# A change to a kernel

A Trainium2 kernel in raw Bass. Each change is traced through the code before it is run; then its result is given, and at the end why.

## The inputs

From the reference program:

~~~python
D_MODEL = 1024
BATCH = 1
SEQ = 512
DEPTH = 1
CHUNK = 64
D_MIX = D_MODEL
D_A = D_MIX // 2
D_B = D_MIX - D_A
H_A = 8
DH_A = D_A // H_A
H_B = 8
DH_B = D_B // H_B
SGU_BLOCK = 128
Q_BLOCK = 128
D_FF = 2816
N_SUB = 3
OFF_Z_A = 0
OFF_Q = 2 * D_A
OFF_K = OFF_Q + D_B
OFF_V = OFF_K + D_B
OFF_F = OFF_V + D_B
N_IN = OFF_F + H_B
EPS = 1e-6
NEG_INF = -1e30
_first_inputs = first_inputs
_narrow_inputs = first_inputs
D_MIX_2 = D_MODEL
D_RWKV = D_MIX_2 // 2
D_CONV = D_MIX_2 - D_RWKV
HEAD_SIZE = 64
N_HEADS = D_RWKV // HEAD_SIZE
LORA_W = 64
LORA_A = 64
LORA_G = 128
CONV_WIDTH = 31
D_SHIFT = 3 * D_RWKV + LORA_W + LORA_A + LORA_G
D_IN = D_SHIFT + 2 * D_CONV
RMS_EPS = 1e-6
GN_EPS = 64e-5
LN_EPS = 1e-5
DECAY_SCALE = math.exp(-0.5)
_first_inputs_2 = second_inputs
_narrow_inputs_2 = second_inputs
DEPTH_3 = 2
ROPE_THETA = 10000.0
A_HEADS = D_MODEL // 128
A_HEAD_DIM = 64
D_A_3 = A_HEADS * A_HEAD_DIM
IDX_HEADS = 8
IDX_DIM = 32
TOPK_MAX = 256
B_HEADS = D_MODEL // 256
def setup_inputs(seed=0):
    out = dict(first_inputs(seed))
    for name, value in second_inputs(seed + 1).items():
        if name != "x":
            out[name + "_2"] = value
    for name, value in third_inputs(seed + 2).items():
        if name != "x":
            out[name + "_3"] = value
    return out
def setup_inputs(seed=0):
    import zlib
    import numpy as np
    out = dict(_drawn_inputs(seed))
    spreads = {}
    factors = {'ffn1_norm_post_2': 2.754,
     'g_mix_3': 8.0,
     'lam_q1_3': 8.0,
     'lam_k1_3': 8.0,
     'lam_q2_3': 8.0,
     'lam_k2_3': 8.0,
     'g_subln_3': 25.296,
     'g_ffn_3': 8.0,
     'g_final_3': 8.881}
    for name, (base, spread) in spreads.items():
        noise = np.random.default_rng([zlib.crc32(name.encode()), seed]).standard_normal(out[name].shape)
        drawn = base * np.exp(spread * noise) if base else spread * noise
        out[name] = jnp.asarray(drawn.astype(out[name].dtype))
    for name, factor in factors.items():
        out[name] = (out[name] * factor).astype(out[name].dtype)
    return out
~~~

## The kernel

This version passes the check below. Parts that the changes do not touch are left out, as marked.

~~~python
from contextlib import ExitStack
import numpy as np
import concourse.bass as bass
from concourse import mybir
F32 = mybir.dt.float32
F32R = mybir.dt.float32r
BF16 = mybir.dt.bfloat16
ACT = mybir.ActivationFunctionType
ALU = mybir.AluOpType
AX = mybir.AxisListType.X
P = 128
S = 512
D = 1024
KD = D // P
# ... lines 15 to 23 left out
ADA_FIRST = KD
ADA_WEIGHED = (4, 5, 6)
# ... lines 26 to 77 left out
def build_program(nc, T, plan):
# ... lines 79 to 82 left out
    with ctx:
# ... lines 84 to 98 left out
        PV = sb("PV", [P, T["pv"].shape[1]])
# ... lines 100 to 132 left out
        for s_, sub_ in enumerate(plan["subs"]):
# ... lines 134 to 149 left out
        first_loaded = [sem(f"first_loaded{n}") for n in range(ADA_FIRST)]
# ... lines 151 to 153 left out
        ada_used, cv_read, cv_ready, sc_ready = sem("ada_used"), sem("cv_read"), sem("cv_ready"), sem("sc_ready")
        params = sem("params")
# ... lines 156 to 166 left out
        def ada_raw(a):
            n = a % ADA_SLOTS
            return (G if ADA_FIRST > a >= ADA_SLOTS else E)[:, 4 * n:4 * n + 4, :].rearrange("p a b -> p (a b)")
        def ada_unit(a):
            return ada_raw(a).rearrange("p (o k c) -> p o k c", o=2, c=P)
        def ada_arrives(eng, a, i=0):
            if a < ADA_FIRST:
                eng.wait_ge(first_loaded[a], 16)
            else:
                n = a - ADA_FIRST
# ... lines 177 to 186 left out
        for s_, sub_ in enumerate(SUBS_):
# ... lines 188 to 237 left out
        def turn_plan(pairs, beside):
# ... lines 239 to 244 left out
            last = {n: max(x for x, y in enumerate(turns) if y[1] == n) for n in range(len(pairs))}
# ... lines 246 to 248 left out
        def pe_attention(pe, t, pairs, before_scores=lambda n: None, before_turns=lambda: None, beside={}, add=None,
# ... lines 250 to 256 left out
            def additions(pair, x, i):
                added = pair["added"](x, i)
                for a, (left, right, c0) in enumerate(added):
# ... lines 260 to 307 left out
            def attend(n):
# ... lines 309 to 316 left out
                for a, b in enumerate((0, 1, 3, 2)):
# ... lines 318 to 448 left out
        def pe_token_unit(pe, t, h, w, u, banks, free=lambda i: None, order=range(NT)):
            h["unit_arrives"](w + u)
            wh, wl = (x.rearrange("p (k c) -> p k c", k=4) for x in PLACE[w + u])
            for n, i in enumerate(order):
# ... lines 453 to 463 left out
        def act_token_blocks(act, t, used, evacuate, order=range(NT)):
            tokens = t.add("tokens", TOKEN_BLOCKS) - TOKEN_BLOCKS
            for n, i in enumerate(order):
# ... lines 467 to 553 left out
        def act_mix1(act, t, sub, h):
# ... lines 555 to 605 left out
            def between(n):
                if n == -1:
                    h["rsqrt"](4, bank=PM[BANK_O])
# ... lines 609 to 614 left out
            h["rsqrt"](4, bank=PM[1])
            h["high"](Y, order=K_ORDER["mix1"], part=(4, 5, 6, 7))
        def dve_mix1(dve, t, sub, h):
# ... lines 618 to 658 left out
            split(w + 11)
            for m in range(4):
                dve.wait_ge(sgu_done, m + 1)
                ya = YA1[:, m, :].rearrange("p (n i) -> p n i", n=NT)
                bias = SGB[:, m * P:(m + 1) * P].unsqueeze(1).to_broadcast([P, NT, P])
                chain(nc.vector.tensor_tensor(ya, PM[(13 + m) % 8][:].rearrange("p (n i) -> p n i", n=NT), bias, ALU.add))
                nc.vector.tensor_tensor(YA1[:, m, :], YA1[:, m, :], U1[:, m, :], ALU.mult).then_inc(ya_ready, 1)
            t.add("w", 11)
            t.add("proj", 21)
            dve.wait_ge(ya_ready, 4)
            lo = h["low"](Y, order=K_ORDER["mix1"])
            def gated(n):
                if n == 3:
                    split(w + 12)
                if n in (1, 2):
                    for m in (2 * n - 2, 2 * n - 1):
                        nc.vector.scalar_tensor_tensor(Y[:, m, :], YA1[:, m, :], col("gnorm_a", m), R[:], ALU.mult, ALU.mult)\
                            .then_inc(t_ready, 1)
                if n == 4:
                    lo(2)
                    lo(3)
            dve_attention(dve, t, pairs_fox(), chain, between=gated, weighed=lambda n: n == 0 and h["rsqrt"](4, bank=PM[BANK_O]))
            lo(0)
            lo(1)
            h["rsqrt"](4, bank=PM[1])
            for m in range(4):
                nc.vector.scalar_tensor_tensor(Y[:, 4 + m, :], YB1[:, m, :], col("gnorm_b", m), R[:], ALU.mult, ALU.mult)\
                    .then_inc(t_ready, 1)
                if m >= 1:
                    lo(3 + m)
            lo(7)
        kinds_ = [sub_["kind"] for sub_ in plan["subs"]]
        QA3, KA3, VA3 = E[:, 0:4, :], E[:, 4:8, :], E[:, 8:12, :]
        QB3, KB3, VB3 = A[:, 0:4, :], A[:, 4:8, :], A[:, 12:16, :]
        PB3 = [[x[:, 0:3, :].rearrange("p a s -> p (a s)") for x in (E[:, 12:16, :], A[:, 16:19, :])], two_halves(G[:, 0:5, :])]
        IQ3, IK3, OB3 = A[:, 16:18, :], A[:, 18, :], G[:, 12:16, :]
        SC3 = A[:, 19:22, :].rearrange("p a s -> p (a s)")
        SC_AT = {1: 0, 2: 256, 3: 640}
        ROPE = {64: (G[:, 16, :], G[:, 17, :]), 32: (G[:, 18, :], G[:, 19, :])}
        TURN3 = [G[:, 20, :], G[:, 21, :], R0[:]]
        SIN3 = [V[:], R[:]]
        MK3 = G[:, 22:24, :].rearrange("p a s -> p (a s)").bitcast(BF16)
        W3 = sb("W3", [P, NT, 8])
        M8 = sb("M8", [P, 8])
        GLU_LAST = sb("GLU_LAST", [P, S + 30])
        LAM = sb("LAM", [P, 8])
        IW3 = A[0:8, 19, :]
        SWAP = [(i + 16) % 32 for i in range(32)]
        m3_loads, swapped, roped = (sem(n) for n in ("m3_loads", "swapped", "roped"))
        iw_turned, iw_taken = sem("iw_turned"), sem("iw_taken")
        sub_y, sub_root, sub_spread = sem("sub_y"), sem("sub_root"), sem("sub_spread")
        cos_done, sin_done = sem("cos_done"), sem("sin_done")
        sub_squared, sub_summed, sub_read, sub_r0 = (sem(n) for n in ("sub_squared", "sub_summed", "sub_read", "sub_r0"))
        dots_done, dots_read, weighed, keys_taken = (sem(n) for n in ("dots_done", "dots_read", "weighed", "keys_taken"))
        lam_in, lam_sum, lam_exp = sem("lam_in"), sem("lam_sum"), sem("lam_exp")
        TOPK = 128
        MARK = -3.0e38
        LAM_INIT = [0.8 - 0.6 * float(np.exp(-0.3 * layer)) for layer in range(2)]
        N_PROJ3 = 28
        ROPED = [(0, 0, 32, IK3)] + [(1, c, 32, IQ3[:, c, :]) for c in range(2)]
        for first_unit, x_ in ((2, QA3), (8, QB3), (4, KA3), (10, KB3)):
            for m_ in range(4):
                ROPED.append((first_unit + m_ // 2, m_ % 2, 64, x_[:, m_, :]))
# ... lines 722 to 729 stand in the diff
        TOKENS3 = {6: (VA3, 0), 7: (VA3, 1), 12: (VB3, 0), 13: (VB3, 1)}
        def turns_of(u):
            return [(n, r) for n, r in enumerate(ROPED) if r[0] == u]
        AUX3 = [("lambda", 0), ("weights", 0)]
        for u_ in range(1, U3):
            for c_ in (0, 1):
                AUX3 += [("dots", d) for d in DOTS_AFTER.get((u_, c_), [])]
        BANK3 = {key: 6 + n % 2 for n, key in enumerate(AUX3)}
        PROJ3, n_ = {}, 0
        for u_ in range(U3):
            k_ = {0: 2, 6: 0, 7: 4, 12: 0, 13: 4}.get(u_, 2)
            PROJ3[u_] = list(range(n_, n_ + k_))
            n_ += k_
        assert n_ == N_PROJ3
        def pair_diff(hd):
            return dict(two=False, q=lambda i: QB3[:, hd, i * P:(i + 1) * P], k=lambda w: KB3[:, hd, 0:w],
                        added=lambda x, i: [(IDB[:], MKB[:], i * P)], scale=0.125, v=lambda x, k: VB3[:, k, hd * P:(hd + 1) * P],
                        dest=OB3[:, hd, :], minus=LAM[:, 7:8], p=PB3, floor=FLOOR[:, :, hd])
        def pair_dsa(m):
            return dict(two=True, q=lambda i: QA3[:, m, i * P:(i + 1) * P], k=lambda w: KA3[:, m, 0:w],
                        added=lambda x, i: [(IDB[:], MK3[:, SC_AT[i]:SC_AT[i] + (i + 1) * P] if i else MKB[:], 0)],
                        scale=0.125, v=lambda x, k: VA3[:, k, (2 * m + x) * 64:(2 * m + x + 1) * 64],
                        dest=Y[:, m, :], minus=None, p=PB3)
        PAIRS3 = [pair_diff(hd) for hd in range(4)] + [pair_dsa(m) for m in range(4)]
        SUB_AT = {6: (0,)}
        def bank3(j):
            return j % 6 if j < 24 else 4 + (j - 24 + 2) % 4
        pool_t = Tally()
        def pool_mix3(pool, name):
            w0, hl0 = starts[name]
            pool.wait_ge(hl_done, hl0)
            pool.wait_ge(w_used, w0)
            for to, n in zip(ROPE[64] + ROPE[32], ("cos64", "sin64", "cos32", "sin32")):
                pool.dma_start(to, T[n]).then_inc(m3_loads, 16)
            n = pool_t.add("m3")
            pool.wait_ge(m3_loads, 64 * n)
            for n, (_, c, size, to) in enumerate(ROPED):
                x, n_all = TURN3[n % 3], pool_t.add("turns")
                pool.wait_ge(swapped, n_all)
                pool.tensor_tensor(x, x, ROPE[size][0], ALU.mult).then_inc(cos_done, 1)
                pool.wait_ge(cos_done, n_all)
                pool.wait_ge(sin_done, n_all)
                pool.tensor_tensor(to, x, SIN3[n % 2], ALU.add).then_inc(roped, 1)
                pool.wait_ge(roped, n_all)
        def pe_mix3(pe, t, sub, h):
            w, proj0, turns0, dots0 = t("w"), t("proj"), t("turns"), t("dots")
            def bank(j):
                if bank3(j) >= 6:
                    pe.wait_ge(dots_read, dots0 + len(DOTS))
                elif j >= 6:
                    pe.wait_ge(proj_evac, proj0 + (j - 5 if j < 24 else bank3(j) + 19))
                return PM[bank3(j)]
            def aux(key):
                n = AUX3.index(key)
                if n >= 2:
                    kind, before = AUX3[n - 2]
                    if kind == "dots":
                        pe.wait_ge(dots_read, dots0 + DOTS.index(before) + 1)
                    elif kind == "weights":
                        pe.wait_ge(iw_taken, t("iw"))
                    else:
                        pe.wait_ge(lam_exp, t("lam"))
                return PM[BANK3[key]]
            def dot(d):
                i, hd = d
                if d == DOTS[0]:
# ... lines 796 to 799 left out
            def between(u):
                def after(c):
# ... lines 802 to 808 left out
                    for d in DOTS_AFTER.get((u, c), []):
# ... lines 810 to 825 left out
            t.add("dots", len(DOTS))
# ... lines 827 to 870 left out
        def act_mix3(act, t, sub, h):
            w, split, turns0, dots0 = t("w"), h["split"], t("turns"), t("dots")
            def read_dots(u, c):
                for i, hd in DOTS_AFTER.get((u, c), []):
                    n = dots0 + DOTS.index((i, hd)) + 1
# ... lines 876 to 883 left out
            for u in range(U3 - 1):
# ... lines 885 to 893 left out
                for c, j in enumerate(PROJ3[u]):
# ... lines 895 to 912 left out
            t.add("dots", len(DOTS))
# ... lines 914 to 952 left out
        def dve_mix3(dve, t, sub, h):
# ... lines 954 to 970 left out
            def weigh(i, hd):
                n = dots0 + DOTS.index((i, hd)) + 1
# ... lines 973 to 990 left out
            for u in range(U3 - 1):
                for n, r in turns_of(u - 1):
                    rope(n, r)
                for c in (0, 1):
                    for d in DOTS_AFTER.get((u, c), []):
# ... lines 996 to 1006 left out
            t.add("dots", len(DOTS))
# ... lines 1008 to 1139 left out
        step_at = {e: {k: n + 1 for n, k in enumerate(x)} for e, x in (("pe", pe_steps), ("act", act_steps), ("dve", dve_steps))}
# ... lines 1141 to 1234 left out
        def pe_pairs(pe, raise_, after):
            mm = nc.tensor.matmul
            def products(m, a):
# ... lines 1238 to 1246 left out
                for b in range(2):
                    for n in range(NT):
                        for c, to in enumerate(CHUNK_ROWS):
                            tk = slice(n * P + c * CH, n * P + (c + 1) * CH)
                            for par, ro in enumerate(CHUNK_ROWS):
# ... lines 1252 to 1293 left out
            def read_queries(m):
# ... lines 1295 to 1299 left out
                for n in range(NT):
                    for par, to in enumerate(CHUNK_ROWS):
                        for c, rows in enumerate(CHUNK_ROWS):
                            last = mm(tile(fill(c)[to, :], n), tz(par, n, 0, rows), au(m, par, 2, n, rows), start=True, stop=True)
                raise_(last, "r", m)
            def local_values(m):
                for n in range(NT):
                    for part in range(2):
                        for par, to in enumerate(CHUNK_ROWS):
                            for c, rows in enumerate(CHUNK_ROWS):
# ... lines 1310 to 1312 left out
            def merges(m):
                after("act", "yl", m)
                for n in range(NT):
                    for x in range(3):
                        for par, to in enumerate(CHUNK_ROWS):
                            for c, rows in enumerate(CHUNK_ROWS):
# ... lines 1319 to 1434 left out
        def act_mix2(act, t, sub, h):
# ... lines 1436 to 1504 left out
            def merges(m):
                after("pe", "mg", m)
                for c, dest in enumerate((B2, KK2)):
# ... lines 1508 to 1789 left out
        def pool_gains(pool, s):
# ... lines 1791 to 1794 left out
            for c, to in enumerate(GAINS[s]):
                pool.dma_start(to, T["row_" + name][:, S * c:S * c + S]).then_inc(gains_loaded, 16)
        def pool_mixers(pool):
            for s, sub in enumerate(plan["subs"]):
# ... lines 1799 to 1810 left out
        for s_, sub_ in enumerate(plan["subs"]):
# ... lines 1812 to 1818 left out
        def _(sp):
            sp.dma_start(PV[:], T["pv"]).then_inc(params, 16)
            sp.dma_start(ONES[:], T["ones"]).then_inc(params, 16)
            if plan["ada"]:
                for a in range(ADA_FIRST):
# ... lines 1824 to 1846 left out
        def _(pool):
            if plan["ada"]:
# ... lines 1849 to 1853 left out
                with pool.Fori(0, (ADA - ADA_FIRST) // ADA_SLOTS) as i:
                    for a in range(ADA_FIRST, ADA_FIRST + ADA_SLOTS):
# ... lines 1856 to 1860 left out
        def _(pe):
# ... lines 1862 to 1903 left out
            def ada(a, i=0, bank=ADA_BANK, base=0):
                raw = ada_unit(a)
                for c in range(2):
                    out = bank[:, bass.ds(2 * a + c - base + 2 * i, 1)]
                    if a < ADA_FIRST and c == 0:
# ... lines 1909 to 1912 left out
                    else:
                        if a < ADA_FIRST or c == 0:
# ... lines 1915 to 1933 left out
            def part(src, w, i, tokens, begins, ends):
                wh, wl = (x.rearrange("p (k c) -> p k c", k=2) for x in PLACE[w])
                for c in range(2):
                    for n, (xh, xl) in enumerate(src):
# ... lines 1938 to 1960 left out
            def enter(s):
# ... lines 1962 to 1964 left out
                for half in range(2):
                    cols_ = slice(256 * half, 256 * half + 256)
                    for n, banks in enumerate(units):
# ... lines 1968 to 1990 left out
            def ffn(sub, s):
                w, base = t("w"), t("act_ready")
                with_ada = plan["ada"] and s == 0
                def gate_up(u, i=0):
# ... lines 1995 to 1998 left out
                    if with_ada and u in (2, 3):
                        for a in range(2):
                            ada(ADA_FIRST + 2 * (u - 2) + a, bank=PS[2])
                    elif with_ada and u >= 4:
                        ada(ADA_FIRST + u, i)
# ... lines 2004 to 2024 left out
                    pe.wait_ge(ah_done, t("ah") + u + 1 + i)
                    pe.wait_ge(al_done, t("ah") + u + 1 + i)
                def down(u, i=0):
                    arrives(u, i)
                    for x in (0, 2, 3, 1) if with_ada and u == 0 else range(NT):
                        if u == 0 and x == 0 and s in MADE:
                            gains_arrive(pe, s)
                        if u == 0 and x >= 2:
                            pe.wait_ge(act_ready, t("act_ready") - 3 + x)
                        if u == 0 and x == 1 and with_ada:
                            for a in range(ADA - ADA_SLOTS - 2, ADA - ADA_SLOTS):
                                ada(a)
                            pe.wait_ge(cv_read, 3)
                        last = part(acts(u), w + u, x, slice(x * P, (x + 1) * P), u == 0, False)
                    last.then_inc(w_used, 1)
                down(0)
                down(1)
                with pe.Fori(0, DOWN - 5, 2) as i:
                    down(2, i)
                    down(3, i)
                down(DOWN - 3)
                arrives(DOWN - 2)
                leave(s, w + DOWN - 2, acts(DOWN - 2), acts(DOWN - 1), lambda: arrives(DOWN - 1))
                t.add("w", DOWN)
                t.add("ah", DOWN)
            def out_projection(s, order, tokens, freed):
                w = t("w")
                hl0 = t.add("hl", KD) - KD
                def acts(u):
                    return [(HH[:, k, :], HL[:, k, :]) for k in order[2 * u:2 * u + 2]]
                def arrives(u):
                    unit_arrives(w + u)
                    pe.wait_ge(hl_done, hl0 + 2 * u + 2)
                for u in range(2):
                    arrives(u)
                    for i in tokens if u == 0 else range(NT):
                        if u == 0:
                            freed(i)
                        last = part(acts(u), w + u, i, slice(i * P, (i + 1) * P), u == 0, False)
                    last.then_inc(w_used, 1)
                arrives(2)
                leave(s, w + 2, acts(2), acts(3), lambda: arrives(3))
                t.add("w", 4)
            def ada_columns(a):
                raw, out = ada_unit(a), ADA_BANK[:, 2 * a:2 * a + 1]
                ada_arrives(pe, a)
                for k in range(KD):
                    nc.tensor.matmul(out, raw[:, 0, k, :], PV[:, cols["silu_c"] + k:cols["silu_c"] + k + 1],
                                     start=k == 0, stop=k == KD - 1)
            def ada_summed_columns(a):
                pe.wait_ge(ada_summed, a + 1)
                for c in (0, 1) if a in ADA_WEIGHED else (1,):
                    last = nc.tensor.matmul(ADA_BANK[:, 2 * a + c:2 * a + c + 1], ada_unit(a)[:, c, 0, :], ONES[:, 0:1],
                                            start=True, stop=True)
                last.then_inc(ada_used, 1)
            pe.wait_ge(params, N_PARAMS)
            if plan["ada"]:
                for _ in range(16):
                    nc.tensor.matmul(PS[7][:, 0:P], ONES[:], ONES[:], start=True, stop=True)
                pe.wait_ge(sc_ready, 1)
                ada_columns(0)
                ada_columns(1)
                ada_summed_columns(0)
# ... lines 2088 to 2096 stand in the diff
                    pe.wait_ge(cv_read, 1)
                else:
                    t.add("layer")
                    enter(s)
                if sub["kind"] == "ffn":
                    ffn(sub, s)
                else:
                    tokens, freed = pe_mixers[sub["kind"]](pe, t, sub, dict(mm3=mm3, blocks=blocks, unit_arrives=unit_arrives,
                                                                            project=project, norm=norm))
                    out_projection(s, K_ORDER[sub["kind"]], tokens, freed)
                t.add("out", 2 * NT - 1)
        @block.scalar
        def _(act):
            t = Tally()
            chain = Chain(act, sem("act_chain"))
            def split(w, i=0):
                if w >= n_w:
                    return
                act.wait_ge(raw_loaded[w % 2], 16 * (w // 2 + 1) + 8 * i)
                if BEFORE[w] is not None:
                    act.wait_ge(w_used, BEFORE[w] + 1 + i)
                nc.scalar.activation(PLACE[w][0], RAW[:, w % 2, :], ACT.Copy).then_inc(w_hi, 1)
            def rsqrt(n=KD, bank=None):
                e = t.add("norms")
                act.wait_ge(stat_done, e)
                if e > 1:
                    act.wait_ge(r_done, e - 1)
                nc.scalar.activation(R0[:], (PS[4 + e % 2] if bank is None else bank)[:], ACT.Ln, bias=EPS_COL, scale=1.0 / (n * P)).then_inc(ln_done, 1)
                act.wait_ge(ln_done, e)
                nc.scalar.activation(R0[:], R0[:], ACT.Exp, scale=-0.5).then_inc(r0_done, 1)
            def norm_in(order, following=lambda: None):
                if t("norms"):
                    act.wait_ge(stat_done, t("norms"))
                for j, m in enumerate(order):
                    if t("x"):
                        act.wait_ge(x_done, t("x") - KD + j + 1)
                    nc.scalar.activation(SQ[:, m, :], X[:, m, :], ACT.Square).then_inc(sq_done, 1)
                following()
                rsqrt()
            def gains(s):
                for c, to in enumerate(GAINS[s]):
                    act.wait_ge(gains_made, 2 * MADE.index(s) + c + 1)
                    src = (PS[1 + c] if plan["subs"][s]["kind"] == "mix1" else PS[c])
                    nc.scalar.activation(to, src[:], ACT.Copy).then_inc(gains_ready, 1)
            def boundary(s, sub):
                post, onward = sub["post"], s + 1 < len(plan["subs"])
                last_w = t("w")
                def square_out(i):
                    if i:
                        act.wait_ge(sqh_done, t("sqh") + 2 * i)
                    for c in range(2):
                        out_wait(act, t, 2 * i + c)
                        nc.scalar.activation(JUNK[0][:, c * S:(c + 1) * S], PS[2 * i + c][:], ACT.Square,
                                             accum_out=stat(i, c)).then_inc(sqh_done, 1)
                def root_out(i):
                    act.wait_ge(sqh_done, t("sqh") + 2 * i + 2)
                    chain(nc.scalar.activation(stat(i, 2), stat(i, 1), ACT.Identity, bias=EPS_COL, scale=1.0 / D))
                    chain(nc.scalar.activation(stat(i, 3), stat(i, 0), ACT.Ln, bias=stat(i, 2), scale=1.0 / D))
                    nc.scalar.activation(stat(i, 3), stat(i, 3), ACT.Exp, scale=-0.5).then_inc(root_begun, 1)
                def square_in(i):
                    act.wait_ge(x_done, t("x") + i + 1)
                    nc.scalar.activation(JUNK[1], XT[:, i, :], ACT.Square, accum_out=stat(i, 8)).then_inc(sqx_done, 1)
                    act.wait_ge(sqx_done, t("sqx") + i + 1)
# ... lines 2160 to 2208 left out
                        hi(n)
                t.add("x", NT)
                t.add("sqx", NT)
                t.add("sqh", 2 * NT if post else 0)
                t.add("turned", NT if onward else 0)
                t.add("hl", 2 * KD if onward else 0)
            def high(src, shift=None, given=0, ready=lambda m: None, order=range(KD), part=range(KD)):
                if part[0] == 0:
                    t.add("t", KD - given)
                for m in (order[x] for x in part):
                    ready(m)
                    if m >= given:
                        act.wait_ge(t_ready, t("t") - KD + m + 1)
                    if shift:
                        ins = nc.scalar.activation(HH[:, m, :], src[:, m, :], ACT.Identity, bias=col(shift, m))
                    else:
                        ins = nc.scalar.activation(HH[:, m, :], src[:, m, :], ACT.Copy)
                    ins.then_inc(hh_done, 1)
            def ffn(sub, s):
                w, base = t("w"), t("act_ready")
                def silu(u, i=0):
                    act.wait_ge(w_used, w + u + 1 + i)
                    if u >= 2:
                        act.wait_ge(act_ready, base + u - 1 + i)
                    nc.scalar.activation(SG[:, u % 2, :], PS[4 + 2 * (u % 2)][:], ACT.Silu).then_inc(silu_done, 1)
                def high_act(n, i=0):
                    nc.scalar.activation(AH[:, n % 2, :, :], A[:, bass.ds(2 * n + 2 * i, 2), :], ACT.Copy)\
                        .then_inc(ah_done, 1)
                for u in (0, 1):
                    silu(u)
                    split(w + u + 2)
                if s in MADE and s:
                    gains(s)
                with act.Fori(0, KF - 4, 2) as i:
                    for u in (2, 3):
                        silu(u, i)
                        split(w + u + 2, i)
                act.wait_ge(act_ready, base + 4)
                high_act(0)
                high_act(1)
                if s == 0:
                    gains(s)
                for u in (KF - 2, KF - 1):
                    silu(u)
                    split(w + u + 2)
                w = t.add("w", KF)
                t.add("act_ready", KF)
                act.wait_ge(act_ready, t("act_ready"))
                def after_down(u, i=0):
                    act.wait_ge(w_used, w + u + 1 + i)
                    high_act(u + 2, i)
                    split(w + u + 2, i)
                with act.Fori(0, DOWN - 3, 2) as i:
                    after_down(0, i)
                    after_down(1, i)
                after_down(DOWN - 3)
                t.add("w", DOWN)
                act.wait_ge(al_done, t.add("ah", DOWN) - 1)
                split(t("w"))
            act.wait_ge(params, N_PARAMS)
            if plan["ada"]:
                sc = PV[:, cols["silu_c"]:cols["silu_c"] + KD]
                nc.scalar.activation(sc, PV[:, cols["c"]:cols["c"] + KD], ACT.Silu).then_inc(sc_ready, 1)
# ... lines 2272 to 2284 stand in the diff
            high(Y, plan["subs"][0]["shift"])
            t.add("hl", KD)
            for s, sub in enumerate(plan["subs"]):
                if sub["kind"] == "ffn":
                    ffn(sub, s)
                else:
                    act_mixers[sub["kind"]](act, t, sub, dict(split=split, rsqrt=rsqrt, chain=chain, high=high, gains=gains))
                    w = t("w")
                    for u in range(2):
                        act.wait_ge(w_used, w + u + 1)
                        split(w + u + 2)
                    t.add("w", 4)
                    t.add("hl", KD)
                    split(t("w"))
                nc.scalar.preload_act_table_set("natural_log_exp_and_others")
                boundary(s, sub)
                t.add("out", 2 * NT - 1)
        @block.vector
        def _(dve):
            t = Tally()
            chain = Chain(dve, sem("dve_chain"))
            def split(w, i=0):
                if w >= n_w:
                    return
                dve.wait_ge(w_hi, w + 1 + i)
                nc.vector.tensor_tensor(PLACE[w][1], RAW[:, w % 2, :], PLACE[w][0].bitcast(F32),
                                        ALU.subtract).then_inc(w_lo, 1)
            def rsqrt(n=KD, bank=None):
                e = t.add("norms")
                dve.wait_ge(ln_done, e)
                chain(nc.vector.tensor_scalar(V[:], (PS[4 + e % 2] if bank is None else bank)[:], 1.0 / (n * P), EPS, ALU.mult, ALU.add))
                dve.wait_ge(r0_done, e)
                chain(nc.vector.tensor_tensor(R[:], R0[:], R0[:], ALU.mult))
                chain(nc.vector.scalar_tensor_tensor(R[:], R[:], -0.5, V[:], ALU.mult, ALU.mult))
                nc.vector.scalar_tensor_tensor(R[:], R[:], 1.5, R0[:], ALU.add, ALU.mult).then_inc(r_done, 1)
                dve.wait_ge(r_done, e)
            def low(src, shift=None, order=range(KD)):
                def one(m):
                    dve.wait_ge(hh_done, hh0 + list(order).index(m) + 1)
                    nc.vector.scalar_tensor_tensor(HL[:, m, :], src[:, m, :], col(shift, m) if shift else 0.0,
                                                   HH[:, m, :].bitcast(F32), ALU.add, ALU.subtract)\
                        .then_inc(hl_done, 1)
                hh0 = t.add("hh", KD) - KD
                return one
            def norm_in(gain, shift):
                lo = low(Y, shift)
                for m in range(KD):
                    nc.vector.scalar_tensor_tensor(Y[:, m, :], X[:, m, :], col(gain, m), R[:], ALU.mult, ALU.mult)\
                        .then_inc(t_ready, 1)
                    if m >= 1:
                        lo(m - 1)
                lo(KD - 1)
            def ffn(sub, s):
                w, base = t("w"), t("silu")
                def gated(u, i=0):
                    dve.wait_ge(silu_done, base + u + 1 + i)
                    nc.vector.tensor_tensor(A[:, bass.ds(u + i, 1), :].rearrange("p o s -> p (o s)"),
                                            SG[:, u % 2, :], PS[5 + 2 * (u % 2)][:], ALU.mult)\
                        .then_inc(act_ready, 1)
                def low_act(n, i=0):
                    dve.wait_ge(ah_done, t("ah") + n + 1 + i)
                    nc.vector.tensor_tensor(AL[:, n % 2, :, :], A[:, bass.ds(2 * n + 2 * i, 2), :],
                                            AH[:, n % 2, :, :].bitcast(F32), ALU.subtract).then_inc(al_done, 1)
                with_ada = plan["ada"] and s == 0
                def step(u, i=0):
                    gated(u, i)
                    split(w + u + 2, i)
                    if with_ada and u == KF - 4:
                        dve.wait_ge(ada_used, ADA_FIRST + ADA_SLOTS)
                        modulation(2 * ADA_FIRST, 3 * KD)
                        nc.vector.memset(stat(0, 15), 0.0).then_inc(cv_ready, 1)
                    if with_ada:
                        for a in (2 * u, 2 * u + 1) if u < 2 else (u + 2,):
                            ada_sums(ADA_FIRST + a, i)
# ... lines 2359 to 2377 left out
                if with_ada:
                    for u in range(DOWN - 3):
                        after_down(u)
                        if u < ADA_SLOTS:
                            ada_sums(ADA - ADA_SLOTS + u)
# ... lines 2383 to 2467 left out
                    normed(3)
                else:
                    leaves = gained if post else add_out
                    leaves(2)
                    for n in range(KD):
                        lo(n)
                    if last_w + 1 not in ASIDE:
                        split(last_w + 1)
                    leaves(3)
                    if not post:
                        normed(2)
                    else:
                        add_out(2)
                        add_out(3)
                        normed(2)
                    normed(3)
                    for n in range(KD, 2 * KD):
                        lo(n)
                    t.add("hh", 2 * KD)
                    t.add("turned", NT)
                t.add("x", NT)
                t.add("sqx", NT)
                t.add("hg", 2 * NT)
                t.add("sqh", 2 * NT if post else 0)
            def ada_sums(a, i=0):
                raw = ada_unit(a)
                silu_c = PV[:, cols["silu_c"]:cols["silu_c"] + KD].unsqueeze(2)
                scaled = 3 * a - len([b for b in ADA_WEIGHED if b < a])
                if a in ADA_WEIGHED:
                    dve.wait_ge(ada_weighted, ADA_WEIGHED.index(a) + 1)
                    for n, half in enumerate((4, 2, 1)):
                        if n:
                            dve.wait_ge(ada_scaled, scaled + n)
                        nc.vector.tensor_tensor(raw[..., 0:half, :], raw[..., 0:half, :], raw[..., half:2 * half, :], ALU.add)\
                            .then_inc(ada_summed if half == 1 else ada_scaled, 1)
                    return
                ada_arrives(dve, a, i)
                if a < ADA_FIRST:
                    x, by = raw[:, 1, :, :], silu_c.to_broadcast([P, KD, P])
                else:
                    x, by = raw, silu_c.unsqueeze(1).to_broadcast([P, 2, KD, P])
                nc.vector.tensor_tensor(x, x, by, ALU.mult).then_inc(ada_scaled, 1)
                for n, half in enumerate((4, 2, 1)):
                    dve.wait_ge(ada_scaled, scaled + n + 1 + 3 * i)
                    nc.vector.tensor_tensor(x[..., 0:half, :], x[..., 0:half, :], x[..., half:2 * half, :], ALU.add)\
                        .then_inc(ada_summed if half == 1 else ada_scaled, 1)
            def modulation(a, b):
                bank = TAIL_BANK[:, 0:b - a] if b > 2 * (ADA - ADA_SLOTS) else (PS[2] if a == 2 * ADA_FIRST else ADA_BANK)[:, a:b]
                nc.vector.tensor_tensor(CV[:, a:b], bank, PV[:, cols["b_ada"] + a:cols["b_ada"] + b], ALU.add)\
                    .then_inc(cv_read, 1)
                dve.wait_ge(cv_read, t.add("cv"))
                for v in range(a // KD, -(-b // KD)):
                    c0, c1 = max(a, v * KD), min(b, (v + 1) * KD)
                    sub, what, m = v // 3, v % 3, c0 - v * KD
                    if what == 0:
                        continue
                    name, factor = ("npre", 1.0) if what == 1 else ("npost", 0.5 if sub != 1 else 1.0)
                    g = PV[:, cols[f"{name}{sub}"] + m:cols[f"{name}{sub}"] + m + c1 - c0]
                    cv = CV[:, c0:c1]
                    chain(nc.vector.scalar_tensor_tensor(cv, cv, 1.0, g, ALU.add, ALU.mult))
                    if factor != 1.0:
                        chain(nc.vector.tensor_scalar(cv, cv, factor, None, ALU.mult))
            dve.wait_ge(params, N_PARAMS)
# ... lines 2531 to 2539 stand in the diff
                modulation(0, 2 * ADA_FIRST)
            norm_in(plan["subs"][0]["pre"], plan["subs"][0]["shift"])
            dve.wait_ge(cn_loaded, 16)
            for to, name in ((IDB, "ident"), (MKC, "causal"), (MKB, "chunked")):
                nc.vector.tensor_copy(to[:], const(name)).then_inc(consts_ready, 1)
            nc.vector.tensor_copy(PICK[:], const("pick", 8)).then_inc(consts_ready, 1)
            split(1)
            for s, sub in enumerate(plan["subs"]):
                if sub["kind"] == "ffn":
                    ffn(sub, s)
                else:
                    dve_mixers[sub["kind"]](dve, t, sub, dict(split=split, rsqrt=rsqrt, chain=chain, low=low))
                    w = t("w")
                    for u in range(2):
                        split(w + u + 2)
                    t.add("w", 4)
                    split(t("w"))
                boundary(s, sub)
                t.add("out", 2 * NT - 1)
                if plan["ada"] and s == 0:
                    dve.wait_ge(ada_used, ADA)
                    modulation(2 * (ADA - ADA_SLOTS), VECTORS * KD)
def more_vectors(a, v):
    v["fox_b"] = np.concatenate([a["fox_b_f"][0], np.zeros(P - 8, np.float32)])
    v["gnorm_a"] = a["gnorm_a_g"][0]
    v["gnorm_b"] = a["gnorm_b_g"][0]
    for to, n in (("mu", "shift_mu"), ("w0", "w0"), ("a0", "a0"), ("k_k", "k_k"), ("k_a", "k_a"), ("gn_w", "gn_w"),
                  ("gn_b", "gn_b"), ("conv_b", "conv_b"), ("conv_ln_w", "conv_ln_w"), ("conv_ln_b", "conv_ln_b")):
        v[to] = a[n + "_2"][0]
    v["r_k"] = a["r_k_2"][0].reshape(-1)
    v["conv_dw"] = a["conv_dw_2"][0].reshape(-1)
    none = np.zeros(P - 64, np.float32)
    for i in range(2):
        v[f"g_sub{i}"] = a["g_subln_3"][i]
        v[f"lam{i}"] = np.concatenate([x for n in ("q1", "q2", "k1", "k2") for x in (a[f"lam_{n}_3"][i], none)])
def constants():
    q, k = np.arange(P)[:, None], np.arange(P)[None]
    return {"ident": np.eye(P, dtype=np.float32),
            "pick": np.tile(np.eye(8, 8, dtype=np.float32), (16, 1)) * (np.arange(P) % 32 < 8)[:, None].astype(np.float32),
            "blocks": (q // 64 == k // 64).astype(np.float32),
            "centre": (q == k) - (q // 64 == k // 64).astype(np.float32) / np.float32(64),
            "later": np.concatenate([k[:, :64] > q % 64, k[:, :64] >= q % 64], axis=1).astype(np.float32),
            "causal": np.where(k <= q, 0.0, -BIG).astype(np.float32),
            "chunked": np.where(k // 64 <= q // 64, 0.0, -BIG).astype(np.float32)}
def more_arrays(a, plan):
    def rows(v):
        return np.ascontiguousarray(np.broadcast_to(v, (P, v.size)))
    out = {}
    kinds = [s["kind"] for s in plan["subs"]]
    if "mix1" in kinds:
        out["ln_g"], out["ln_b"] = rows(a["sgu_ln_g"][0]), rows(a["sgu_ln_b"][0])
        out["sgu_w"] = np.ascontiguousarray(a["sgu_w"][0].transpose(2, 0, 1))
        b = a["sgu_b"][0].reshape(4, 2, P)
        out["sgu_b"] = np.ascontiguousarray(np.repeat(b, 64, axis=1).transpose(1, 0, 2).reshape(P, S))
    if "mix2" in kinds:
        out["lora_up"] = np.concatenate([a["w_up_2"][0], a["a_up_2"][0]])
        q, k = np.arange(P)[:, None], np.arange(P)[None]
        q, k = q % 64, k[:, :64]
        out["levels"] = np.concatenate([(q >> l + 1 == k >> l + 1) & (k >> l & 1 == 1) & (q >> l & 1 == 0)
                                        for l in range(6)] + [q == k] + [np.arange(P)[:, None] // 64 == np.arange(32)[None]]
                                       + [-1.0 * (np.arange(P)[:, None] % 32 == np.arange(P)[None] // 64)], axis=1).astype(np.float32)
        out["g_up"] = np.ascontiguousarray(a["g_up_2"][0])
# ... lines 2602 to 2724 left out
~~~

## The check

Each version is built for the chip and then run in the instruction-level simulator with its race detector on. The run must end, and the outputs must be finite and agree with the reference within bounds. A version can fail by a data race, a semaphore race, a deadlock, NaN or inf, wrong values, a read of memory that it has not written, or a refusal by the build. The simulator fills memory that was never written with NaN and refuses most reads of bytes that still belong to an earlier tile.

## Change 1, to the kernel above

~~~diff
--- before.py
+++ after.py
@@ -722,8 +722,8 @@
         ROPED.sort(key=lambda r: (r[0], r[1]))
         ROUNDS = [(i, n) for i in (1, 2, 3) for n in range(TOPK // 8)]
         DOTS = [(i, hd) for i in (1, 2, 3) for hd in range(8)]
-        SLOTS3 = [(3, 1), (4, 0), (4, 1), (5, 0), (5, 1), (6, 0), (7, 0), (8, 0)]
-        DOTS_AFTER = {x: DOTS[3 * n:3 * n + 3] for n, x in enumerate(SLOTS3)}
+        SLOTS3 = [(3, 0), (3, 1), (4, 0), (4, 1), (5, 0), (5, 1), (6, 0), (7, 0), (8, 0), (8, 1), (9, 0), (9, 1)]
+        DOTS_AFTER = {x: DOTS[2 * n:2 * n + 2] for n, x in enumerate(SLOTS3)}
         TAKES = {4: 3, 5: 4, 6: 7, 7: 9, 8: 8, 9: 4, 10: 2, 11: 2, 12: 3, 13: 1}
         TAKES_LATE = {0: 1, 1: 2, 2: 2}
         U3 = 14
@@ -2088,9 +2088,12 @@
                 ada_summed_columns(1)
             norm()
             if plan["ada"]:
-                for a in (2, 3, 7):
-                    ada_columns(a)
-                for a in range(2, ADA_FIRST):
+                ada_columns(2)
+                ada_columns(3)
+                ada_summed_columns(2)
+                ada_summed_columns(3)
+                ada_columns(7)
+                for a in range(4, ADA_FIRST):
                     ada_summed_columns(a)
             for s, sub in enumerate(plan["subs"]):
                 if s == 0:
@@ -2272,13 +2275,14 @@
             nc.scalar.preload_act_table_set("natural_log_exp_and_others")
             act.wait_ge(x_loaded, 16)
             def weigh_ada(a):
+                act.wait_ge(sc_ready, 1)
                 ada_arrives(act, a)
                 for k in range(KD):
                     column = PV[:, cols["silu_c"] + k:cols["silu_c"] + k + 1]
                     last = nc.scalar.activation(ada_unit(a)[:, :, k, :], ada_unit(a)[:, :, k, :], ACT.Copy, scale=column)
                 last.then_inc(ada_weighted, 1)
-            norm_in(range(KD))
-            for a in ADA_WEIGHED:
+            norm_in(range(KD), lambda: weigh_ada(ADA_WEIGHED[0]))
+            for a in ADA_WEIGHED[1:]:
                 weigh_ada(a)
             split(0)
             split(1)
@@ -2531,9 +2535,13 @@
             t.add("sq", KD)
             if plan["ada"]:
                 dve.wait_ge(sc_ready, 1)
-                for a in range(ADA_FIRST):
+                for a in range(5):
                     ada_sums(a)
-            rsqrt()
+                rsqrt()
+                for a in range(5, ADA_FIRST):
+                    ada_sums(a)
+            else:
+                rsqrt()
             split(0)
             if plan["ada"]:
                 dve.wait_ge(ada_used, ADA_FIRST)
~~~

### Trace

1. Hunks in order.
   - Hunk 1: `SLOTS3` grows from 8 to 12 places and `DOTS_AFTER` gives 2 dots per place instead of 3. This touches PSUM banks 6 and 7, `dots_done`, `dots_read`, `weighed`, `SC3`, and the order of rounds in `TAKES`.
   - Hunk 2: PE runs `ada_columns(2)`, `(3)`, then summed 2 and 3, then columns 7, then summed 4 to 7. This touches `ADA_BANK`, `ada_summed`, `ada_used`.
   - Hunk 3: ACT runs `weigh_ada(4)` between the squares and `rsqrt`, with a new wait on `sc_ready`. This touches `ada_weighted`.
   - Hunk 4: DVE runs `rsqrt` between `ada_sums(4)` and `ada_sums(5)`. This touches `V`, `R`, `ln_done`, `r0_done`, `r_done`, `ada_scaled`.

2. Does every dot still get a place? `DOTS` has 3·8 = 24 entries and 12·2 = 24. By index the new places are: (3,0) 0-1, (3,1) 2-3, (4,0) 4-5, (4,1) 6-7, (5,0) 8-9, (5,1) 10-11, (6,0) 12-13, (7,0) 14-15, (8,0) 16-17, (8,1) 18-19, (9,0) 20-21, (9,1) 22-23. The loop `for u_ in range(1, U3): for c_ in (0, 1)` meets them in that order, so `AUX3` keeps its content and order. `BANK3` is therefore unchanged: dot 0 in bank 6, dot 1 in bank 7, dot 23 in bank 7.

3. Are the bank waits still right? `aux` at dot d (n = d + 2) waits for the read of entry n-2 by `DOTS.index(before) + 1`, a global number. Dot 0 waits `lam_exp`, dot 1 `iw_taken`, dot 2 `dots_read` ≥ dots0 + 1, dot 23 ≥ dots0 + 22. None depends on the grouping.

4. Can a projection meet banks 6 or 7 while dots are pending? `PROJ3` counts run 12 up to unit 5, 0 for unit 6, 4 for unit 7, 8 for units 8-11, so j = 24 begins in unit 13. `bank3(24)` is 6 and `bank3(25)` is 7, and both wait for all 24 `dots_read`. The last dot is now issued in unit 9, so the wait can be met. For j < 24 the bank is j % 6, never 6 or 7.

5. Does a top-k round start before its scores are whole? `TAKES` cumulated: unit 4 → 3, 5 → 7, 6 → 14, 7 → 23, 8 → 31, 9 → 35. Rounds 0-15 belong to i = 1, 16-31 to i = 2, 32-47 to i = 3.
   - i = 1 needs dot 7, in (4,1). The old code had dots 6-8 in (4,1) and also took 3 rounds in unit 4, so rounds have to come after place c = 1 of their unit there.
   - i = 2: rounds 16-22 fall in unit 7, and dot 15 is weighed at (7,0), ahead of them under the same placement.
   - i = 3: unit 9 takes rounds 31-34, of which 32-34 are of i = 3, and dot 23 is weighed at (9,1), ahead of them under the same placement.
   The lines that issue the rounds are left out; their order is deduced from unit 4 of the passing version.

6. Can the earlier first dot at (3,0) hang? It needs `IK3` (unit 0) and `IQ3` (unit 1) roped. DVE does `turns_of(u - 1)` at the start of unit u, so turns 1 and 2 are roped in DVE's unit 2, with Pool following; neither needs PE to go beyond unit 2. The wait inside `dot` is left out, as is the place where PE issues lambda and weights. `IK3` and `ROPED` put the index key in unit 0, but the exact place of the weights turn is unseen. If it fell behind (3,0), dot 1 would wait on `iw_taken` for ever. That stays a residual risk.

7. Is there a cycle of ACT and DVE at the added places (8,1), (9,0), (9,1)? Turns 11, 12 are unit 8 and 13, 14 unit 9. With three `TURN3` buffers, turn 14 needs turn 11 released; DVE ropes 11 and 12 at the start of unit 9, before its weighing. Place (4,1) has this same shape: turn 8 needs turn 5, roped at the start of unit 4. No cycle shows. ACT calls by (u, c), and in units 8 and 9 both c values occur.

8. Are the dot operands still alive in unit 9? `IQ3` is A 16-17, `IK3` A 18, `SC3` A 19-21. Units 8-11 write `QB3` (A 0-3) and `KB3` (A 4-7); `VB3` (A 12-15) comes later. The overlap of A 16-18 with `PB3` concerns attention, which comes after the last dot. `IW3` lies in row 19 under `SC3`; the first `SC3` write follows the weights taken in `W3` if step 6 holds. The staging buffer between ACT and DVE is in left-out lines.

9. Hunk 2, counts. DVE sums 0..7 in order and PE waits `a + 1` in the order 0..7. Summed 2 waits 3, summed 3 waits 4, summed 4 waits 5, summed 7 waits 8. `ada_used` still rises once per unit to 8, which DVE's `dve.wait_ge(ada_used, ADA_FIRST)` needs.

10. Could a reload overwrite a unit still to be read? `ada_used` reaches 3 and 4 only after columns 2 and 3 were issued ahead of them; the Trainium skill's tensor engine page states that matmuls start and complete in program order. Columns 7 precede summed 7. Units with a < 8 beyond the slots sit in `G`, and the loop loads to `E`.

11. Does interleaving disturb accumulation in `ADA_BANK`? Each `ada_columns` group is k = 0..7 uninterrupted. The PSUM page says a first matmul clears bits over the bank but not data, so a closed group keeps its value. No group is open when summed 2 starts. Columns 7 is likewise whole.

12. Do PE reads of unit 2's `raw[:, 0]` meet DVE's in-place work? For a < 8 unweighed, DVE uses `raw[:, 1, :, :]` only. Disjoint.

13. Hunk 3. `weigh_ada(4)` reads `silu_c`, written by ACT itself; the new `act.wait_ge(sc_ready, 1)` orders that. Its data waits `first_loaded[4]`. `ada_weighted` still counts 4, 5, 6 as 1, 2, 3.

14. Hunks 3 and 4 together, as a cycle check. ACT: squares, weigh 4, Ln (needs PE `stat_done`), Exp, weigh 5, 6. PE before norm needs `ada_summed` ≥ 2, from DVE sums 0 and 1, which need only loads and `sc_ready`. DVE sums 4 needs `ada_weighted` ≥ 1, issued before ACT's wait on PE. DVE `rsqrt` needs Ln and Exp, which precede weigh 5. Then sums 5 waits 2 and sums 6 waits 3. PE summed 4..7 and DVE `modulation` follow. All can be met.

15. `ada_scaled`: units 0-3 give 12; a = 4 has `scaled` = 12 and waits 13, 14; a = 5 gives 14; a = 6 gives 16; a = 7 gives 21 - 3 = 18. `rsqrt` does not raise this semaphore.

16. Can DVE's earlier read of `PS[5]` collide with PE's ada matmuls? Before the change, PE's columns 2, 3, 7 already ran unordered against ACT's Ln read of `PS[5]`, and summed 7 against DVE's read. A shared bank would have been an unordered access in the passing version, so `ADA_BANK` is elsewhere. ACT's Ln and DVE's read remain ordered by `ln_done`.

17. Weighing. No fault is found in printed lines. The riskiest new access is the round of i = 3 in unit 9 reading `SC3` after dot 23 at (9,1); the DVE order of `DOTS_AFTER` before the rounds, together with DVE's waits on its own writes to `SC3`, closes it. The left-out weights turn and staging buffer keep some doubt, with a hang or a late score as the likely form. The forecast is a pass.

Verdict before the run: it passes the check (chance of passing: 84 in 100).

### Result

The version passed the check. It also gave the right result on a Trainium2 chip.

## Why change 1 passed

A near version failed with a data race:

~~~text
RaceCondition: Single-core race (core 0)
READ(PV) without proper synchronization with prior op WRITE(PV) which is Activation instruction #1, but this READ is only synchronized with Activation instructions through #0.
Prior Instruction I-15699 : ACT Activation wait:S[params]>=32 out=[dt.float32@PV_set+9:[[390, 128], [1, 8]]] in=[dt.float32@PV_set+1:[[390, 128], [1, 8]], 0, 1, 0] func=ActivationFunctionType.Silu  update:S[sc_ready]++1
[cut]
~~~

From that version to this one:

~~~diff
--- before.py
+++ after.py
@@ -2276,4 +2276,5 @@
             act.wait_ge(x_loaded, 16)
             def weigh_ada(a):
+                act.wait_ge(sc_ready, 1)
                 ada_arrives(act, a)
                 for k in range(KD):
~~~

`weigh_ada` reads the `silu_c` columns of `PV` as `scale`, and ACT's own Silu writes them. In the passing kernel `norm_in(range(KD))` ended with `rsqrt()` before any `weigh_ada`. That `rsqrt` waits on `stat_done`, which PE presumably raises in `norm()` (its body is left out), after its own `pe.wait_ge(sc_ready, 1)`. The Silu was therefore complete, through PE.

Passing `lambda: weigh_ada(ADA_WEIGHED[0])` as `following` puts unit 4's read ahead of that `rsqrt`. The waits printed before it are on loads: `x_loaded`, and `first_loaded` in `ada_arrives`. The added `act.wait_ge(sc_ready, 1)` restores the order directly.

The near version differs by that line alone. Its message names the Silu write of `PV_set+9`, 8 columns, updating `sc_ready`, and a READ(PV) synchronized only through Activation #0. The reader is likely the first scaled Copy of `weigh_ada(4)`.

The deciding rule comes from the message: queue order on ACT does not order a read after a write. The Trainium skill's VectorE page agrees, reporting a ScalarE accumulator output read stale as the next op's `scale`. Here the squares of `norm_in` stand between write and read. Whether the near version would read stale on a chip was not run.

The trace in hindsight. The forecast was right. Step 13 decided it: `silu_c`, "written by ACT itself; the new `act.wait_ge(sc_ready, 1)` orders that". It did not say what protected the read before, namely `stat_done` through PE. 

Step 17 ranked the `SC3` round of unit 9 as the riskiest access, and closed it with an order whose round-issuing lines are left out; the near version's fault was at step 13's place. Step 5's placement of the rounds is inferred the same way. Step 6's place of the weights turn and step 8's staging buffer also rested on left-out lines. The pass settles both of those doubts and the cycle checks of steps 7 and 14, for this schedule.

To carry over. When a change moves an ACT read ahead of a cross-engine wait, check whether that wait also covered an earlier ACT write of the same bytes. If so, look for a direct wait on the write's own semaphore before the moved read.
